# A change to a kernel

A Trainium2 kernel in Tile for eight cores. Each change is traced through the code before it is run; then its result is given, and at the end why.

## The inputs

From the reference program:

~~~python
D_MODEL = 1024
BATCH = 1
SEQ = 1024
DEPTH = 2
HEAD_DIM = 64
GRID_W = 64
RMS_EPS = 1e-6
NEG = -1e30
A_HEADS = 8
B_HEADS = 8
DILATED_BRANCHES = ((128, 1), (512, 4), (2048, 16))
WIN_BLOCK = 128
NA_ROWS = 8
NA_COLS = 16
C_HEADS = 16
Q_LORA = 384
KV_LORA = 128
QK_NOPE = 64
QK_ROPE = 32
V_DIM = 64
ROPE_THETA = 10000.0
Q_BLOCK = 128
T5_BUCKETS = 32
T5_MAX_DIST = 1024
T5_HEADS = max(A_HEADS, C_HEADS)
D_FF = -(-8 * D_MODEL // (3 * 256)) * 256
N_EVEN = (DEPTH + 1) // 2
N_ODD = DEPTH // 2
kernel_name = "hybrid_dilated_natten_mla_encoder"
_drawn_inputs = setup_float32
def setup_float32(seed: int = 0) -> dict:
    key = jax.random.key(0)
    ks = jax.random.split(key, 20)
    f32 = jnp.float32
    def w(k, shape, fan_in):
        return jax.random.normal(k, shape, f32) * (fan_in ** -0.5)
    def gain(k, shape):
        return 1.0 + 0.01 * jax.random.normal(k, shape, f32)
    mix_a_b = (A_HEADS + B_HEADS) * HEAD_DIM
    return {
        "x": jax.random.normal(ks[0], (BATCH, SEQ, D_MODEL), f32),
        "t5_table": 0.1 * jax.random.normal(ks[1], (T5_BUCKETS, T5_HEADS), f32),
        "attn_norm": gain(ks[2], (DEPTH, D_MODEL)),
        "ffn_norm": gain(ks[3], (DEPTH, D_MODEL)),
        "even_w_in": w(ks[4], (N_EVEN, D_MODEL, 3 * mix_a_b), D_MODEL),
        "na_rpb": 0.1 * jax.random.normal(ks[5], (N_EVEN, B_HEADS, 2 * NA_ROWS - 1, 2 * NA_COLS - 1), f32),
        "even_w_out": w(ks[6], (N_EVEN, mix_a_b, D_MODEL), mix_a_b),
        "odd_w_in": w(ks[7], (N_ODD, D_MODEL, Q_LORA + KV_LORA + QK_ROPE), D_MODEL),
        "mla_q_norm": gain(ks[8], (N_ODD, Q_LORA)),
        "mla_w_uq": w(ks[9], (N_ODD, Q_LORA, C_HEADS * (QK_NOPE + QK_ROPE)), Q_LORA),
        "mla_kv_norm": gain(ks[10], (N_ODD, KV_LORA)),
        "mla_w_uk": w(ks[11], (N_ODD, KV_LORA, C_HEADS * QK_NOPE), KV_LORA),
        "mla_w_uv": w(ks[12], (N_ODD, KV_LORA, C_HEADS * V_DIM), KV_LORA),
        "odd_w_out": w(ks[13], (N_ODD, C_HEADS * V_DIM, D_MODEL), C_HEADS * V_DIM),
        "ffn_w_gate": w(ks[14], (DEPTH, D_MODEL, D_FF), D_MODEL),
        "ffn_w_up": w(ks[15], (DEPTH, D_MODEL, D_FF), D_MODEL),
        "ffn_w_down": w(ks[16], (DEPTH, D_FF, D_MODEL), D_FF),
        "final_norm": gain(ks[17], (D_MODEL,)),
    }
def setup_float32(seed=0):
    import zlib
    import numpy as np
    out = dict(_drawn_inputs(seed))
    spreads = {}
    factors = {'t5_table': 4.676,
     'attn_norm': 8.0,
     'ffn_norm': 5.646,
     'na_rpb': 4.706,
     'mla_q_norm': 8.0,
     'mla_kv_norm': 8.0,
     'final_norm': 5.748}
    for name, (base, spread) in spreads.items():
        noise = np.random.default_rng([zlib.crc32(name.encode()), seed]).standard_normal(out[name].shape)
        drawn = base * np.exp(spread * noise) if base else spread * noise
        out[name] = __import__('jax').numpy.asarray(drawn.astype(out[name].dtype))
    for name, factor in factors.items():
        out[name] = (out[name] * factor).astype(out[name].dtype)
    return out
def setup_inputs():
    return {k: jnp.asarray(v).astype(jnp.bfloat16) for k, v in setup_float32(0).items()}
~~~

## The kernel

This version passes the check below. Parts that the changes do not touch are left out, as marked.

~~~python
import math
from contextlib import ExitStack
import numpy as np
import concourse.bass as bass
from concourse import mybir
from concourse.masks import make_identity
from concourse.replica_groups import get_cc_xor_peer_info
BF = mybir.dt.bfloat16
FH = mybir.dt.float16
F32 = mybir.dt.float32
FR = mybir.dt.float32r
ALU = mybir.AluOpType
ACTF = mybir.ActivationFunctionType
GROUPS = [list(range(8))]
BIG = 60000.0
EPS = 1e-6
S = 1024
R1, R2 = 5, 6
def input_shard_spec():
    ax = ("core_a", "core_b", "hbm")
    return {
        "na_rpb": (None, ax, None, None),
        "mla_w_uq": (None, None, ax),
        "mla_w_uk": (None, None, ax),
        "mla_w_uv": (None, None, ax),
    }
def _bucket(rel):
    n = np.abs(rel)
    nf = np.maximum(n, 8).astype(np.float32)
    large = 8 + (np.log(nf / np.float32(8)) / np.float32(math.log(128)) * 8).astype(np.int32)
    large = np.minimum(large, 15)
    return np.where(rel > 0, 16, 0) + np.where(n < 8, n, large)
def _consts():
    rel = np.arange(2048) - 1023
    bk = _bucket(rel)
    oh = np.zeros((34, 2048), np.float16)
    oh[bk, np.arange(2048)] = -1.0
    a = np.abs(rel)
    cnt = (a <= 64).astype(int) + ((a <= 256) & (rel % 4 == 0)) + (rel % 16 == 0)
    cadd = np.where(cnt > 0, -np.log(np.maximum(cnt, 1)), BIG).astype(np.float32)
    oh[32] = cadd
    oh[33] = cadd - oh[32].astype(np.float32)
    c = np.arange(64)
    c0 = np.clip(c - 8, 0, 48)
    ok = (c[None] >= c0[:, None]) & (c[None] < c0[:, None] + 16)
    cm = np.where(ok, 0.0, BIG).astype(np.float32)
    cm = np.ascontiguousarray(np.concatenate([cm, cm], 0)[::-1])
    pos = np.arange(S, dtype=np.float32)
    fr = (10000.0 ** (-np.arange(0, 32, 2, dtype=np.float32) / 32)).astype(np.float32)
    ang = pos[:, None] * fr[None]
    cos, sin = np.cos(ang).astype(np.float32), np.sin(ang).astype(np.float32)
    ktab = np.concatenate([cos, cos, -sin, sin], 1).astype(np.float32)
    sc = -(96.0**-0.5)
    qtab = (sc * np.concatenate([cos, cos, -sin, sin], 1).T).astype(np.float32)
    return oh, cm, np.ascontiguousarray(ktab), np.ascontiguousarray(qtab)
def kernel(tc, ins, outs):
    nc = tc.nc
# ... lines 58 to 62 left out
    f_d = nc.dram_tensor("f_scratch", [3, 2048], FH)
    r_d = nc.dram_tensor("r_scratch", [15, 192], FH)
    x_d = ins["x"][0]
    out = outs[0]
    pid = nc.sync.partition_id()
    PE = mybir.EngineType.PE
    DVE = mybir.EngineType.DVE
    ACT = mybir.EngineType.Activation
    POOL = mybir.EngineType.Pool
    with ExitStack() as es:
        cst = es.enter_context(tc.sbuf_pool(name="cst", bufs=1))
        ring1 = es.enter_context(tc.sbuf_pool(name="ring1", bufs=R1))
        wk = es.enter_context(tc.sbuf_pool(name="wk", bufs=1))
        ps = es.enter_context(tc.psum_pool(name="ps", bufs=1))
        ph0 = ExitStack()
        p0 = ph0.enter_context(tc.sbuf_pool(name="p0", bufs=1))
        rot = {"a": 0}
        def ps_a(name, shape=(128, 2, 512)):
            rot["a"] ^= 1
            return ps.tile(list(shape), F32, tag=f"a{1 - rot['a']}", bufs=1, name=name)
        def ps_o(shape, name):
            return ps.tile(shape, F32, tag="o", bufs=2, name=name)
        def ps_t(shape, dt, name):
            return ps.tile(shape, dt, tag="t", bufs=2, name=name)
        g0b = cst.tile([128, 8], BF, name="g0b")
        nc.sync.dma_start(out=g0b[:], in_=ins["attn_norm"][0].rearrange("(c p) -> p c", p=128))
        wv = ins["even_w_in"][0].rearrange("(c p) (i h d) -> p c i h d", p=128, i=6, h=8)
        wraw = p0.tile([128, 8, 6, 64], BF, name="wraw")
        xown = cst.tile([128, 1024], BF, name="xown")
        nc.sync.dma_start(out=xown[:], in_=x_d[bass.ds(pid * 128, 128), :])
        def load_w(i, after=None):
            d = nc.sync.dma_start(out=wraw[:, :, i, :], in_=wv[:, :, i, bass.ds(pid, 1), :].rearrange("p c h d -> p c (h d)"))
            if after is not None:
                hold(d, after)
        def hold(d, after):
            tc.add_manual_dep(d.ins, after.ins.name, mybir.DependencyInfo(mybir.DependencyClass.Sync, mybir.DependencyReason.DATA), reason="pace")
        tb = cst.tile([34, 3], BF, name="tb")
        nc.gpsimd.memset(tb[32:34, 0:1], 1.0)
        nc.gpsimd.memset(tb[32:34, 1:3], 0.0)
        load_w(0)
        load_w(1)
        nc.sync.dma_start(out=tb[0:32, 0:1], in_=ins["t5_table"][:, bass.ds(pid, 1)])
        nc.sync.dma_start(out=tb[0:32, 1:3], in_=ins["t5_table"][:, bass.ds(pid * 2, 2)])
        oh = p0.tile([34, 2048], FH, tag="a4", name="oh")
        nc.gpsimd.dma_start(out=oh[:], in_=oh_d[:, :])
        rpb = p0.tile([15, 31], BF, name="rpb")
        nc.sync.dma_start(out=rpb[:], in_=ins["na_rpb"][0, 0])
        cm = cst.tile([128, 64], F32, name="cm")
        nc.sync.dma_start(out=cm[:], in_=cm_d[:, :])
        wtile = cst.tile([128, 512], BF, name="wtile")
        nc.vector.memset(wtile[:], 1.0)
        def warm(n):
            t = ps_t([128, 512], F32, "warm")
            for _ in range(n):
                nc.tensor.matmul(t[:], wtile[:, 0:128], wtile[:], start=True, stop=True)
        identb = cst.tile([128, 128], BF, name="identb")
        identh = cst.tile([128, 128], FH, name="identh")
        make_identity(nc, identb[:])
        nc.gpsimd.tensor_copy(identh[:], identb[:])
        identr = cst.tile([128, 128], FH, name="identr")
        nc.gpsimd.memset(identr[:], 0.0)
        nc.gpsimd.affine_select(out=identr[:], in_=identr[:], compare_op=ALU.not_equal, fill=1.0, base=-127, pattern=[[1, 128]], channel_multiplier=1)
        nhalf = cst.tile([128, 8], F32, name="nhalf")
        nc.gpsimd.memset(nhalf[:], -0.5)
        g2 = cst.tile([128, 8, 2, 1], F32, name="g2")
        def prstd(dst, ms, add):
            t = wk.tile([128, 1], F32, tag="pw", bufs=3, name="pw")
            nc.gpsimd.tensor_scalar(t[:], ms, add, None, ALU.add)
            nc.gpsimd.tensor_tensor(dst, t[:], nhalf[:, 0:1], ALU.pow)
        sqj = wk.tile([128, 1024], BF, tag="sqj", name="sqj")
        ssq_own = cst.tile([128, 1], F32, name="ssq_own")
        GW = [512, 512, 512, 512, 512, 256]
        DR = [8, 8, 6]
        NRING = R1 + R2
        plan, W, ring = [], {}, {"issued": 0, "done": 0}
        ring2 = []
        ALLP = slice(0, 128)
        def pump(limit=99, after=None):
            n = 0
            while ring["issued"] < len(plan) and ring["issued"] - ring["done"] < NRING and n < limit:
                i = ring["issued"]
                if i % NRING >= R1 and not ring2:
                    return
                key, shape, parts = plan[i]
                if i % NRING < R1:
                    t = ring1.tile([128, 4096], BF, tag="w", name=f"w{i}")
                else:
                    t = ring2[-1].tile([128, 4096], BF, tag="w2", bufs=R2, name=f"w{i}")
                w = t[:, 0:shape[0] * shape[1]].rearrange("p (a b) -> p a b", a=shape[0])
                for pp_, src in parts:
                    d = nc.sync.dma_start(out=w[pp_], in_=src)
                    if after is not None:
                        tc.add_manual_dep(d.ins, after.ins.name, mybir.DependencyInfo(mybir.DependencyClass.Sync, mybir.DependencyReason.DATA), reason="pace")
                W[key] = w
                ring["issued"] += 1
                n += 1
        def pump_to(total):
            pump(max(0, total - ring["issued"]))
        for l in range(2):
# ... lines 162 to 171 left out
            wu = ins["ffn_w_up"][l].rearrange("(c p) f -> p c f", p=128)
            wd = ins["ffn_w_down"][l].rearrange("(f p) n -> p f n", p=128)
            o = 0
            for i, n in enumerate(GW):
                plan.append((("g", l, i), (8, n), [(ALLP, wg[:, :, o:o + n])]))
                plan.append((("u", l, i), (8, n), [(ALLP, wu[:, :, o:o + n])]))
                o += n
            for half in range(2):
                o = 0
                for i, n in enumerate(DR):
                    plan.append((("d", l, half, i), (n, 512), [(ALLP, wd[:, o:o + n, half * 512:half * 512 + 512])]))
                    o += n
        xT = p0.tile([128, 8, 8, 128], FR, name="xT")
        xTo = p0.tile([128, 8, 128], FR, name="xTo")
        xTb = xT[:].bitcast(BF)
        wqk = p0.tile([128, 2, 8, 128], FR, name="wqk")
        wvh = p0.tile([128, 8, 2, 64], FH, name="wvh")
        qk = [ps_a("qkA")]
        A, B = slice(0, 64), slice(64, 128)
        def fold(h, c):
            ks = slice(2 * c, 2 * c + 2)
            nc.vector.tensor_tensor(wqk[:, h, ks, :].rearrange("p k (i d) -> p k i d", i=2), wraw[:, ks, 3 * h:3 * h + 2, :], g2[:, ks].to_broadcast([128, 2, 2, 64]), ALU.mult)
        def qk_mm(h, hf, dst):
            for kc in range(8):
                nc.tensor.matmul(dst, wqk[:, h, kc, :], xT[:, hf * 4:hf * 4 + 4, kc, :], start=(kc == 0), stop=(kc == 7))
        f_sb = p0.tile([3, 2048], FH, tag="c4", name="f_sb")
        vs = cst.tile([128, 8, 2, 65], FH, tag="v", name="vs")
        nc.gpsimd.memset(vs[:, :, :, 64:65], 1.0)
        es.enter_context(tc.manual_schedule(engines={PE, DVE, ACT, POOL}))
        nc.vector.tensor_scalar(g2[:, :, 0, 0], g0b[:], -0.125, None, ALU.mult)
        nc.vector.tensor_copy(g2[:, :, 1, 0], g0b[:])
        warm(11)
        strips = [cst.tile([128, 1920], FH, name=f"strip{i}") for i in range(3)]
        def bias_mm(i):
            fp = ps_o([128, 512], "fp")
            nc.tensor.matmul(fp[0:3, :], tb[:], oh[:, i * 512:(i + 1) * 512], start=True, stop=True)
            nc.scalar.copy(f_sb[:, i * 512:(i + 1) * 512], fp[0:3, :])
        rst_all = cst.tile([128, 8, 1], F32, name="rst_all")
        rst_own = cst.tile([128, 1], F32, name="rst_own")
        for half in range(2):
            tp = ps_t([128, 4, 128], BF, "tp")
            for c in range(4):
                kc = half * 4 + c
                nc.tensor.transpose(tp[:, c, :], xown[:, kc * 128:kc * 128 + 128], identb[:])
            if half == 0:
                nc.vector.tensor_copy(xTo[:, 0:4, :], tp[:])
            else:
                gate = nc.scalar.copy(xTo[:, 4:8, :], tp[:])
        nc.scalar.activation(sqj[:], xown[:], ACTF.Square, scale=1.0 / 32.0, accum_out=ssq_own[:])
        for i in (2, 5, 3, 4):
            load_w(i, gate)
        for c in range(4):
            fold(0, c)
        with tc.collective(replica_groups=GROUPS, shared_outs=[xT[:], rst_all[:]], sems=2) as cc:
            inc0 = cc.remote_dma_broadcast_einops(xT[:], xTo[:], remote_sem=cc.sems[0], repeat="R p c f -> S p R c f")
            prstd(rst_own[:], ssq_own[:], EPS)
            inc1 = cc.remote_dma_broadcast_einops(rst_all[:], rst_own[:], remote_sem=cc.sems[1], repeat="R p f -> S p R f")
            cc.wait_inc(cc.sems[0], inc0, acquire=[xT[:]])
            cc.wait_inc(cc.sems[1], inc1, acquire=[rst_all[:]])
        for i in range(4):
            bias_mm(i)
        nc.sync.dma_start(out=f_d[:, :], in_=f_sb[:])
        nc.sync.dma_start(out=strips[0][:], in_=bass.AP(f_d, 0, [[1, 128], [1, 1920]]))
        warm(4)
        rsp = cst.tile([128, 2, 8], BF, name="rsp")
        nc.gpsimd.tensor_copy(rsp[:, 0, :], rst_all[:, :, 0])
        nc.gpsimd.tensor_tensor(rsp[:, 1, :], rst_all[:, :, 0], rsp[:, 0, :], ALU.subtract)
        rstb = p0.tile([128, 1024], F32, name="rstb")
        qk_mm(0, 0, qk[0][:, 0, :])
        for i in range(2):
            bp = ps_o([128, 512], "bp")
            for j in range(4):
                for e in range(2):
                    nc.tensor.matmul(bp[:, j * 128:(j + 1) * 128], rsp[:, e, i * 4 + j:i * 4 + j + 1].to_broadcast([128, 128]), identb[:], start=(e == 0), stop=(e == 1))
            nc.scalar.copy(rstb[:, i * 512:(i + 1) * 512], bp[:])
        qk_mm(0, 1, qk[0][:, 1, :])
        for j in range(4):
            fold(1, j)
        rp = p0.tile([15, 192], FH, name="rp")
        nc.gpsimd.memset(rp[:], 0.0)
        nc.gpsimd.tensor_scalar(rp[:, 80:111], rpb[:], -1.0, None, ALU.mult)
        nc.sync.dma_start(out=r_d[:, :], in_=rp[:])
        sb_ = cst.tile([128, 16, 64], FH, name="sb_")
        nc.gpsimd.memset(sb_[64:128, 15, :], BIG)
        nc.gpsimd.memset(sb_[0:64, 0, :], BIG)
        rsrc = bass.AP(r_d, 32, [[1, 64], [192, 15], [1, 64]])
        nc.sync.dma_start(out=sb_[64:128, 0:15, :], in_=rsrc)
        nc.sync.dma_start(out=sb_[0:64, 1:16, :], in_=rsrc)
        sbi = cst.tile([128, 10, 64], FH, name="sbi")
        def strip_b():
            nc.gpsimd.tensor_tensor(sb_[0:64, 1:16], sb_[0:64, 1:16], cm[0:64, None, :].to_broadcast([64, 15, 64]), ALU.add)
            nc.gpsimd.tensor_tensor(sb_[64:128, 0:15], sb_[64:128, 0:15], cm[64:128, None, :].to_broadcast([64, 15, 64]), ALU.add)
            nc.gpsimd.tensor_copy(sbi[:], sb_[:, 3:13, :])
            nc.gpsimd.memset(sbi[64:128, 8, :], BIG)
            nc.gpsimd.memset(sbi[0:64, 0, :], BIG)
            nc.gpsimd.memset(sbi[:, 9, :], BIG)
        def rev(ap):
            n = ap.shape[1] // 128
            return bass.AP(ap.tensor, ap.offset + 127, [list(ap.ap[0]), [128, n], [-1, 128]])
        qst = [cst.tile([128, 1024], BF, tag=f"q{h}", name=f"qst{h}") for h in range(2)]
        khs = [cst.tile([128, 1024], BF, tag=f"k{h}", name=f"khs{h}") for h in range(2)]
        kls = [cst.tile([128, 1024], BF, tag=f"kl{h}", name=f"kls{h}") for h in range(2)]
        def t128(ap):
            return ap.rearrange("p (a b) -> p a b", b=128)
        qkf = {}
        def split_a(h, hf, src):
            cs = slice(hf * 512, hf * 512 + 512)
            f = qkf[h, hf] = p0.tile([128, 512], F32, name=f"qkf{h}{hf}")
            nc.vector.tensor_tensor(f[:], src, rstb[:, cs], ALU.mult)
            nc.scalar.copy(khs[h][B, cs], f[B])
            nc.scalar.copy(rev(qst[h][A, cs]), t128(f[A]))
        def split_k(eng, h, hf):
            cs = slice(hf * 512, hf * 512 + 512)
            nc.gpsimd.tensor_copy(khs[h][A, cs], khs[h][B, cs])
            eng.tensor_tensor(kls[h][B, cs], qkf[h, hf][B], khs[h][B, cs], ALU.subtract)
            nc.gpsimd.tensor_copy(kls[h][A, cs], kls[h][B, cs])
        def split_q(eng, h, hf):
            cs = slice(hf * 512, hf * 512 + 512)
            eng.tensor_tensor(rev(qst[h][B, cs]), t128(qkf[h, hf][A]), rev(qst[h][A, cs]), ALU.subtract)
        def v_proj(i):
            vp = ps_o([128, 4, 2, 64], "vp")
            for j in range(4):
                r = i * 4 + j
                for kc in range(8):
                    nc.tensor.matmul(vp[:, j], xTb[:, r, kc, 1::2], wvh[:, kc, :, :], start=(kc == 0), stop=(kc == 7))
            for j in range(4):
                r = i * 4 + j
                nc.scalar.activation(vs[:, r, :, 0:64], vp[:, j], ACTF.Copy, scale=rst_all[:, r, :])
        split_a(0, 0, qk[0][:, 0, :])
        split_k(nc.vector, 0, 0)
        split_q(nc.vector, 0, 0)
        split_a(0, 1, qk[0][:, 1, :])
        split_k(nc.vector, 0, 1)
        nc.gpsimd.tensor_tensor(wvh[:], wraw[:, :, 2::3, :], g2[:, :, 1:2].to_broadcast([128, 8, 2, 64]), ALU.mult)
        qkb = [ps_t([128, 512], F32, f"qkb{i}") for i in range(2)]
        qk_mm(1, 0, qkb[0][:])
        for i in (1, 2):
            nc.sync.dma_start(out=strips[i][:], in_=bass.AP(f_d, i * 2048, [[1, 128], [1, 1920]]))
        def mid0(i):
            if i == 0:
                qk_mm(1, 1, qkb[1][:])
                strip_b()
            elif i < 3:
                v_proj(i - 1)
        def end0(i):
            if i < 2:
                split_a(1, i, qkb[i][:])
                split_k(nc.gpsimd, 1, i)
            elif i == 2:
                split_q(nc.vector, 0, 1)
                split_q(nc.gpsimd, 1, 0)
                split_q(nc.gpsimd, 1, 1)
            elif i == 6:
                open_p1()
        gains = {}
        def load_gain(key, ap):
            g = cst.tile([128, 1024], BF, name=f"gain_{key}")
            nc.sync.dma_start(out=g[:], in_=ap.rearrange("(o n) -> o n", o=1).to_broadcast([128, 1024]))
            gains[key] = g
        gq = cst.tile([128, 4], BF, name="gq")
        kt = cst.tile([128, 64], F32, name="kt")
        L1 = {}
        def open_p1():
            ph0.close()
            p1 = es.enter_context(tc.sbuf_pool(name="p1", bufs=1, reuse_waits="tile"))
            ring2.append(p1)
            L1["w1"] = p1.tile([128, 8, 544], BF, name="w1")
            L1["wuq"] = p1.tile([128, 3, 2, 128], BF, name="wuq")
            L1["wuk"] = p1.tile([128, 128], BF, name="wuk")
            L1["wuv"] = p1.tile([128, 128], BF, name="wuv")
            L1["qt"] = p1.tile([128, 1024], F32, name="qt")
            L1["GK"] = p1.tile([128, 8, 2, 128], FH, name="GK")
            L1["GQ"] = p1.tile([128, 8, 3, 128], FH, name="GQ")
            pump_to(8)
            nc.gpsimd.memset(L1["qt"][0:64, :], -(96.0 ** -0.5))
        def load_l1():
            nc.sync.dma_start(out=L1["w1"][:], in_=ins["odd_w_in"][0].rearrange("(c p) n -> p c n", p=128))
            uqv = ins["mla_w_uq"][0].rearrange("(c p) (h n) -> p c h n", p=128, h=2)
            for c in range(3):
                nc.sync.dma_start(out=L1["wuq"][:, c, :, 0:96], in_=uqv[:, c])
                nc.sync.dma_start(out=L1["wuq"][:, c, :, 96:112], in_=uqv[:, c, :, 80:96])
                nc.sync.dma_start(out=L1["wuq"][:, c, :, 112:128], in_=uqv[:, c, :, 64:80])
            nc.sync.dma_start(out=L1["wuk"][:], in_=ins["mla_w_uk"][0])
            nc.sync.dma_start(out=L1["wuv"][:], in_=ins["mla_w_uv"][0])
            nc.sync.dma_start(out=gq[:, 0:3], in_=ins["mla_q_norm"][0].rearrange("(c p) -> p c", p=128))
            nc.sync.dma_start(out=gq[:, 3:4], in_=ins["mla_kv_norm"][0].rearrange("(c p) -> p c", p=128))
            nc.sync.dma_start(out=kt[:], in_=ktab_d[bass.ds(pid * 128, 128), :])
            nc.sync.dma_start(out=L1["qt"][64:128, :], in_=qtab_d[:, :])
            load_gain("a1", ins["attn_norm"][1])
        load_gain("f0", ins["ffn_norm"][0])
        pump()
        def attention(ot, units, mid=None, end=None):
            oall = {}
            def stage1(u):
                w = u["w"]
                sp = ps.tile([128, 2, 512], F32, tag=u["slot"], bufs=1, name="s")
                spf = sp[:].rearrange("p a b -> p (a b)")
                u["scores"](spf)
                sb = wk.tile([128, 1024], F32, tag="sbs", bufs=3, name="sbs")
                nm = wk.tile([128, 1], F32, tag="nm", bufs=4, name="nm")
                nc.vector.tensor_tensor_reduce(sb[:, 0:w], spf[:, 0:w], u["strip"], 1.0, 3.0e38, ALU.add, ALU.min, nm[:])
                u["sb"], u["nm"] = sb, nm
            def stage1b(u):
                w = u["w"]
                p = wk.tile([128, 1024], FH, tag="p", bufs=3, name="p")
                nc.scalar.activation(p[:, 0:w], u["sb"][:, 0:w], ACTF.Exp, bias=u["nm"][:], scale=-1.0)
                u["p"] = p
            def stage2(u):
                nk = u["w"] // 128
                pt = ps_t([128, 8, 128], FH, "pt")
                for c in range(nk):
                    nc.tensor.transpose(pt[:, c, :], u["p"][:, c * 128:(c + 1) * 128], identh[:])
                pts = wk.tile([128, 8, 128], FH, tag="pts", bufs=3, name="pts")
                if u["evac"] == "v":
                    nc.vector.tensor_copy(pts[:, 0:nk, :], pt[:, 0:nk, :])
                else:
                    nc.scalar.copy(pts[:, 0:nk, :], pt[:, 0:nk, :])
                u["pts"] = pts
            def stage3(u):
                nk = u["w"] // 128
                t, h = u["t"], u["h"]
                if t not in oall:
                    oall[t] = wk.tile([128, 2, 64], FH, tag="oall", bufs=9, name="oall")
                op = ps_o([128, 65], "op")
                for c in range(nk):
                    nc.tensor.matmul(op[:], u["pts"][:, c, :], u["v"](c), start=(c == 0), stop=(c == nk - 1))
                rd = wk.tile([128, 1], F32, tag="rd", bufs=4, name="rd")
                nc.vector.reciprocal(rd[:], op[:, 64:65])
                if u["norm"] == "a":
                    nc.scalar.activation(oall[t][:, h, :], op[:, 0:64], ACTF.Copy, scale=rd[:])
                else:
                    nc.vector.tensor_scalar(oall[t][:, h, :], op[:, 0:64], rd[:], None, ALU.mult)
            def stage4(u):
                if u["h"] == 1:
                    tq = ps_o([128, 128], "tq")
                    nc.tensor.matmul(tq[:], oall[u["t"]][:].rearrange("p a d -> p (a d)"), identr[:], start=True, stop=True)
                    nc.scalar.copy(ot[:, u["t"], :], tq[:])
            n = len(units)
            for i in range(n + 4):
# ... lines 411 to 424 left out
        def exchange(ot, got):
            with tc.collective(replica_groups=GROUPS, shared_outs=[got[:]], sems=1) as cc:
                inc = cc.remote_dma_broadcast_einops(got[:], ot[:], remote_sem=cc.sems[0], rearrange="R p S f -> S p R f")
                cc.wait_inc(cc.sems[0], inc, acquire=[got[:]])
        NB = [(0, 512, 7), (0, 512, 5)] + [(128 * t - 256, 640, None) for t in range(2, 6)] + [(512, 512, 3), (512, 512, 1)]
        def units0(t):
            qs = slice(t * 128, (t + 1) * 128)
            def mk(h, k0, w, strip, evac):
                def scores(sp):
                    for a0 in range(0, w, 512):
                        n = min(512, w - a0)
                        nc.tensor.matmul(sp[:, a0:a0 + n], qst[h][:, qs], khs[h][:, k0 + a0:k0 + a0 + n], start=True, stop=False)
                        nc.tensor.matmul(sp[:, a0:a0 + n], qst[h][:, qs], kls[h][:, k0 + a0:k0 + a0 + n], start=False, stop=True)
                return dict(t=t, h=h, w=w, scores=scores, strip=strip, norm="av"[h], v=lambda c: vs[:, k0 // 128 + c, h, :], evac=evac)
            off = 896 - 128 * t
            k0, w, jr = NB[t]
            sB = sbi[:].rearrange("p a b -> p (a b)") if jr is None else sb_[:, jr:jr + 8, :].rearrange("p a b -> p (a b)")
            return mk(0, 0, 1024, strips[0][:, off:off + 1024], "vvavvavv"[t]), mk(1, k0, w, sB, "va"[t % 2])
        ot0 = cst.tile([128, 8, 128], FH, tag="ot", name="ot0")
        un = [units0(t) for t in range(8)]
        order0 = [un[t][h] for h in range(2) for t in range(8)]
        for i, u in enumerate(order0):
            u["slot"] = f"a{i % 2}"
        attention(ot0, order0, mid0, end0)
        got0 = cst.tile([128, 8, 128], FH, tag="got", name="got0")
        warm(5)
        exchange(ot0, got0)
        PIECES = [(0, 512), (512, 384), (896, 128)]
        def residual(dst, psum, resid, gain, i, st):
            o, n = PIECES[i]
            cs = slice(o, o + n)
            nc.vector.tensor_tensor(dst[:, cs], psum, resid[:, cs], ALU.add)
            j = wk.tile([128, 512], BF, tag="sqj", name="sqj2")
            nc.scalar.activation(j[:, 0:n], dst[:, cs], ACTF.Square, scale=1.0 / 32.0, accum_out=st["ssq"][:, i:i + 1])
            nc.vector.tensor_tensor(st["xg"][:, cs], dst[:, cs], gain[:, cs], ALU.mult)
            if i == 1:
                nc.vector.tensor_scalar(st["ssq"][:, 3:4], st["ssq"][:, 0:1], st["ssq"][:, 1:2], EPS, ALU.add, ALU.add)
        def norm_state():
            xg = wk.tile([128, 1024], F32, tag="sbs", bufs=3, name="xg")
            ssq = wk.tile([128, 4], F32, tag="ssq", bufs=2, name="ssq")
            return dict(xg=xg, ssq=ssq)
        def out_proj(got, l, resid, gain, name):
            x1 = cst.tile([128, 1024], F32, tag="xres", bufs=2, name=name)
# ... lines 468 to 479 left out
        def norm_rows(st, dst):
            r = wk.tile([128, 1], F32, tag="nr", bufs=2, name="nr")
            prstd(r[:], st["ssq"][:, 2:3], st["ssq"][:, 3:4])
            nc.vector.tensor_scalar(dst[:, 0:640], st["xg"][:, 0:640], r[:], None, ALU.mult)
            nc.scalar.activation(dst[:, 640:1024], st["xg"][:, 640:1024], ACTF.Copy, scale=r[:])
        def transpose_rows(h, name):
            hT = wk.tile([128, 8, 128], FH, tag="hT", name=name)
            for half in range(2):
                tp = ps_t([128, 4, 128], FH, "htp")
                for c in range(4):
                    cc_ = half * 4 + c
                    nc.tensor.transpose(tp[:, c, :], h[:, cc_ * 128:(cc_ + 1) * 128], identh[:])
                if half == 0:
                    nc.vector.tensor_copy(hT[:, 0:4, :], tp[:])
                else:
                    nc.scalar.copy(hT[:, 4:8, :], tp[:])
            return hT
        fin = {}
        def ffn(x1, st1, l, name, pump_ok, next_gain):
            h = wk.tile([128, 1024], FH, tag="h", name="hff")
            norm_rows(st1, h)
            hT = transpose_rows(h, "hTf")
            aT = wk.tile([128, 22, 128], FH, tag="aT", name="aT")
            f0 = 0
            for gi, n in enumerate(GW):
# ... lines 505 to 511 left out
                sg = wk.tile([128, 4, 128], F32, tag="sbs", bufs=3, name="sg")
# ... lines 513 to 517 left out
            if l == 1:
                for nm_, n in (("N", 3), ("F", 4)):
                    fin[nm_] = ring1.tile([128, n, 1024], BF, tag="w", name=f"fin{nm_}")
                    nc.gpsimd.memset(fin[nm_][:], 0.0)
            x2 = cst.tile([128, 1024], F32, tag="xres", bufs=2, name=name)
# ... lines 523 to 540 left out
        h = wk.tile([128, 1024], FH, tag="h", name="h1")
# ... lines 542 to 544 left out
        dmy = wk.tile([128, 1], F32, name="dmy")
# ... lines 546 to 553 left out
        ssc = wk.tile([128, 2], F32, name="ssc")
        sq3 = wk.tile([128, 512], BF, tag="sqj", name="sqj3")
        nc.scalar.activation(sq3[:, 384:512], pB[:, 0:128], ACTF.Square, scale=128.0 ** -0.5, accum_out=ssc[:, 1:2])
        rc = wk.tile([128, 2], F32, name="rc")
        prstd(rc[:, 1:2], ssc[:, 1:2], EPS)
        cn = wk.tile([128, 640], FH, name="cn")
        nc.gpsimd.memset(cn[:, 512:576], 0.0)
        ka = wk.tile([128, 64], F32, name="ka")
# ... lines 562 to 569 left out
        G = wk.tile([128, 5, 128], FH, name="G")
        nc.gpsimd.memset(G[:, 4, :], 0.0)
        tp = ps_t([128, 5, 128], FH, "ctp")
# ... lines 573 to 577 left out
        for c in range(3):
            nc.tensor.transpose(tp[:, c, :], cn[:, c * 128:(c + 1) * 128], identh[:])
        nc.vector.tensor_tensor(G[:, 0:3, :], tp[:, 0:3, :], gq[:, 0:3, None].to_broadcast([128, 3, 128]), ALU.mult)
        warm(8)
        GK, GQ = L1["GK"], L1["GQ"]
        v1 = cst.tile([128, 8, 2, 65], FH, tag="v", name="v1")
        nc.gpsimd.memset(v1[:, :, :, 64:65], 1.0)
        with tc.collective(replica_groups=GROUPS, shared_outs=[GK[:], GQ[:]], sems=2) as cc:
            inc0 = cc.remote_dma_broadcast_einops(GK[:], G[:, 3:5, :], remote_sem=cc.sems[0], repeat="R p c f -> S p R c f")
            inc1 = cc.remote_dma_broadcast_einops(GQ[:], G[:, 0:3, :], remote_sem=cc.sems[1], repeat="R p c f -> S p R c f")
            cc.wait_inc(cc.sems[0], inc0, acquire=[GK[:]])
            cc.wait_inc(cc.sems[1], inc1, acquire=[GQ[:]])
        qT = [cst.tile([128, 1024], FH, tag=f"q{h}", name=f"qT{h}") for h in range(2)]
        kT = [cst.tile([128, 1024], FH, tag=f"k{h}", name=f"kT{h}") for h in range(2)]
        for hf in range(2):
            cs = slice(hf * 512, hf * 512 + 512)
            rs = slice(hf * 4, hf * 4 + 4)
            kp = ps_a("kp", (128, 4, 128))
            nc.tensor.matmul(kp[:], L1["wuk"][:], GK[:, rs, 0, :], start=True, stop=True)
            kpf = kp[:].rearrange("p a b -> p (a b)")
            nc.scalar.copy(kT[0][0:64, cs], kpf[0:64])
            nc.vector.tensor_copy(kT[1][0:64, cs], kpf[64:128])
            nc.gpsimd.tensor_copy(kT[0][64:128, cs], GK[64:128, rs, 1, :])
            nc.gpsimd.tensor_copy(kT[1][64:128, cs], GK[64:128, rs, 1, :])
        def v_mm(i):
            vp = ps_o([128, 4, 2, 64], "vp1")
            for j in range(4):
                nc.tensor.matmul(vp[:, j], GK[:, i * 4 + j, 0, :], L1["wuv"][:], start=True, stop=True)
            nc.scalar.copy(v1[:, i * 4:i * 4 + 4, :, 0:64], vp[:])
        def q_mm(hh, hf, slot):
            cs = slice(hf * 512, hf * 512 + 512)
            rs = slice(hf * 4, hf * 4 + 4)
            qp = ps.tile([128, 4, 128], F32, tag=slot, bufs=1 if slot[0] == "a" else 2, name="qp")
            for c in range(3):
                mm = nc.tensor.matmul(qp[:], L1["wuq"][:, c, hh, :], GQ[:, rs, c, :], start=(c == 0), stop=(c == 2))
            nc.vector.tensor_tensor(rev(qT[hh][:, cs]), qp[:], L1["qt"][:, cs].rearrange("p (a b) -> p a b", b=128), ALU.mult)
            return mm
# ... lines 615 to 618 left out
        pump(after=first)
        load_gain("f1", ins["ffn_norm"][1])
        load_gain("fin", ins["final_norm"])
        def hook1(i):
            if i == 3:
                q_mm(0, 1, "t")
            elif i == 4:
                q_mm(1, 1, "t")
        def mk1(t, h, evac):
            qs = slice(t * 128, (t + 1) * 128)
            off = 896 - 128 * t
            def scores(sp):
                for hf in range(2):
                    cs = slice(hf * 512, hf * 512 + 512)
                    nc.tensor.matmul(sp[:, cs], qT[h][:, qs], kT[h][:, cs], start=True, stop=True)
            return dict(t=t, h=h, w=1024, scores=scores, strip=strips[1 + h][:, off:off + 1024], v=lambda c: v1[:, c, h, :], evac=evac, norm="av"[h], slot=f"a{h}")
        ot1 = cst.tile([128, 8, 128], FH, tag="ot", name="ot1")
# ... lines 636 to 640 left out
        got1 = cst.tile([128, 8, 128], FH, tag="got", name="got1")
# ... lines 642 to 646 left out
        ob = wk.tile([128, 1024], BF, tag="h", name="ob")
# ... lines 648 to 651 left out
        def route(base, r):
            return get_cc_xor_peer_info(base + r, r)
        with tc.collective(replica_groups=GROUPS, shared_outs=[finN[:], finF[:]], sems=2) as cc:
            for arm in tc.SwitchCoreId([mybir.EngineType.Pool], n=128):
                rank = arm.logical % 8
                base = arm.logical - rank
                if rank == 0:
                    cc.wait_entry_barrier(synchronizes=[])
                    for i, (buf, rs) in enumerate(((finN, range(1, 4)), (finF, range(4, 8)))):
                        n = sum(bin(route(base, r).peer_dma_mask).count("1") for r in rs)
                        cc.wait_inc(cc.sems[i], n, acquire=[buf[:]])
                else:
                    to = route(base, rank)
# ... lines 665 to 669 left out
~~~

## The check

Each version is built for the chip and then run in the instruction-level simulator with its race detector on. The run must end, and the outputs must be finite and agree with the reference within bounds. A version can fail by a data race, a semaphore race, a deadlock, NaN or inf, wrong values, a read of memory that it has not written, or a refusal by the build. The simulator fills memory that was never written with NaN and refuses most reads of bytes that still belong to an earlier tile. Tile gives a tile its slot at its first write; tiles of one tag take their slots in the order in which the code first writes them, while other ready work may be reordered; a deadlock over slots is found when the kernel is built.

## Change 1, to the kernel above

~~~diff
--- before.py
+++ after.py
@@ -44,7 +44,7 @@
     c0 = np.clip(c - 8, 0, 48)
     ok = (c[None] >= c0[:, None]) & (c[None] < c0[:, None] + 16)
     cm = np.where(ok, 0.0, BIG).astype(np.float32)
-    cm = np.ascontiguousarray(np.concatenate([cm, cm], 0)[::-1])
+    cm = np.ascontiguousarray(np.concatenate([cm, cm], 0)[::-1].astype(np.float16))
     pos = np.arange(S, dtype=np.float32)
     fr = (10000.0 ** (-np.arange(0, 32, 2, dtype=np.float32) / 32)).astype(np.float32)
     ang = pos[:, None] * fr[None]
@@ -99,15 +99,24 @@
         tb = cst.tile([34, 3], BF, name="tb")
         nc.gpsimd.memset(tb[32:34, 0:1], 1.0)
         nc.gpsimd.memset(tb[32:34, 1:3], 0.0)
+        rpb = p0.tile([15, 31], BF, name="rpb")
+        nc.sync.dma_start(out=rpb[:], in_=ins["na_rpb"][0, 0])
+        nc.sync.dma_start(out=tb[0:32, 0:1], in_=ins["t5_table"][:, bass.ds(pid, 1)])
+        nc.sync.dma_start(out=tb[0:32, 1:3], in_=ins["t5_table"][:, bass.ds(pid * 2, 2)])
+        xch = [p0.tile([128, 2, 1024], BF, name=f"xch{c}") for c in range(4)]
+        def load_x(c, after=None):
+            d = nc.sync.dma_start(out=xch[c][:], in_=x_d[c * 256:(c + 1) * 256, :].rearrange("(j p) d -> p j d", p=128))
+            if after is not None:
+                hold(d, after)
         load_w(0)
         load_w(1)
-        nc.sync.dma_start(out=tb[0:32, 0:1], in_=ins["t5_table"][:, bass.ds(pid, 1)])
-        nc.sync.dma_start(out=tb[0:32, 1:3], in_=ins["t5_table"][:, bass.ds(pid * 2, 2)])
-        oh = p0.tile([34, 2048], FH, tag="a4", name="oh")
+        load_x(0)
+        load_w(3)
+        load_w(4)
+        load_x(1)
+        oh = wk.tile([34, 2048], FH, tag="sbs", bufs=3, name="oh")
         nc.gpsimd.dma_start(out=oh[:], in_=oh_d[:, :])
-        rpb = p0.tile([15, 31], BF, name="rpb")
-        nc.sync.dma_start(out=rpb[:], in_=ins["na_rpb"][0, 0])
-        cm = cst.tile([128, 64], F32, name="cm")
+        cm = cst.tile([128, 64], FH, name="cm")
         nc.sync.dma_start(out=cm[:], in_=cm_d[:, :])
         wtile = cst.tile([128, 512], BF, name="wtile")
         nc.vector.memset(wtile[:], 1.0)
@@ -181,20 +190,14 @@
                 for i, n in enumerate(DR):
                     plan.append((("d", l, half, i), (n, 512), [(ALLP, wd[:, o:o + n, half * 512:half * 512 + 512])]))
                     o += n
-        xT = p0.tile([128, 8, 8, 128], FR, name="xT")
-        xTo = p0.tile([128, 8, 128], FR, name="xTo")
+        xT = p0.tile([128, 8, 1024], FR, name="xT")
         xTb = xT[:].bitcast(BF)
         wqk = p0.tile([128, 2, 8, 128], FR, name="wqk")
         wvh = p0.tile([128, 8, 2, 64], FH, name="wvh")
-        qk = [ps_a("qkA")]
         A, B = slice(0, 64), slice(64, 128)
-        def fold(h, c):
-            ks = slice(2 * c, 2 * c + 2)
-            nc.vector.tensor_tensor(wqk[:, h, ks, :].rearrange("p k (i d) -> p k i d", i=2), wraw[:, ks, 3 * h:3 * h + 2, :], g2[:, ks].to_broadcast([128, 2, 2, 64]), ALU.mult)
-        def qk_mm(h, hf, dst):
-            for kc in range(8):
-                nc.tensor.matmul(dst, wqk[:, h, kc, :], xT[:, hf * 4:hf * 4 + 4, kc, :], start=(kc == 0), stop=(kc == 7))
-        f_sb = p0.tile([3, 2048], FH, tag="c4", name="f_sb")
+        def fold(eng, h):
+            eng.tensor_tensor(wqk[:, h].rearrange("p k (i d) -> p k i d", i=2), wraw[:, :, 3 * h:3 * h + 2, :], g2[:].to_broadcast([128, 8, 2, 64]), ALU.mult)
+        f_sb = wk.tile([3, 2048], FH, tag="sbs", bufs=3, name="f_sb")
         vs = cst.tile([128, 8, 2, 65], FH, tag="v", name="vs")
         nc.gpsimd.memset(vs[:, :, :, 64:65], 1.0)
         es.enter_context(tc.manual_schedule(engines={PE, DVE, ACT, POOL}))
@@ -208,45 +211,6 @@
             nc.scalar.copy(f_sb[:, i * 512:(i + 1) * 512], fp[0:3, :])
         rst_all = cst.tile([128, 8, 1], F32, name="rst_all")
         rst_own = cst.tile([128, 1], F32, name="rst_own")
-        for half in range(2):
-            tp = ps_t([128, 4, 128], BF, "tp")
-            for c in range(4):
-                kc = half * 4 + c
-                nc.tensor.transpose(tp[:, c, :], xown[:, kc * 128:kc * 128 + 128], identb[:])
-            if half == 0:
-                nc.vector.tensor_copy(xTo[:, 0:4, :], tp[:])
-            else:
-                gate = nc.scalar.copy(xTo[:, 4:8, :], tp[:])
-        nc.scalar.activation(sqj[:], xown[:], ACTF.Square, scale=1.0 / 32.0, accum_out=ssq_own[:])
-        for i in (2, 5, 3, 4):
-            load_w(i, gate)
-        for c in range(4):
-            fold(0, c)
-        with tc.collective(replica_groups=GROUPS, shared_outs=[xT[:], rst_all[:]], sems=2) as cc:
-            inc0 = cc.remote_dma_broadcast_einops(xT[:], xTo[:], remote_sem=cc.sems[0], repeat="R p c f -> S p R c f")
-            prstd(rst_own[:], ssq_own[:], EPS)
-            inc1 = cc.remote_dma_broadcast_einops(rst_all[:], rst_own[:], remote_sem=cc.sems[1], repeat="R p f -> S p R f")
-            cc.wait_inc(cc.sems[0], inc0, acquire=[xT[:]])
-            cc.wait_inc(cc.sems[1], inc1, acquire=[rst_all[:]])
-        for i in range(4):
-            bias_mm(i)
-        nc.sync.dma_start(out=f_d[:, :], in_=f_sb[:])
-        nc.sync.dma_start(out=strips[0][:], in_=bass.AP(f_d, 0, [[1, 128], [1, 1920]]))
-        warm(4)
-        rsp = cst.tile([128, 2, 8], BF, name="rsp")
-        nc.gpsimd.tensor_copy(rsp[:, 0, :], rst_all[:, :, 0])
-        nc.gpsimd.tensor_tensor(rsp[:, 1, :], rst_all[:, :, 0], rsp[:, 0, :], ALU.subtract)
-        rstb = p0.tile([128, 1024], F32, name="rstb")
-        qk_mm(0, 0, qk[0][:, 0, :])
-        for i in range(2):
-            bp = ps_o([128, 512], "bp")
-            for j in range(4):
-                for e in range(2):
-                    nc.tensor.matmul(bp[:, j * 128:(j + 1) * 128], rsp[:, e, i * 4 + j:i * 4 + j + 1].to_broadcast([128, 128]), identb[:], start=(e == 0), stop=(e == 1))
-            nc.scalar.copy(rstb[:, i * 512:(i + 1) * 512], bp[:])
-        qk_mm(0, 1, qk[0][:, 1, :])
-        for j in range(4):
-            fold(1, j)
         rp = p0.tile([15, 192], FH, name="rp")
         nc.gpsimd.memset(rp[:], 0.0)
         nc.gpsimd.tensor_scalar(rp[:, 80:111], rpb[:], -1.0, None, ALU.mult)
@@ -257,71 +221,116 @@
         rsrc = bass.AP(r_d, 32, [[1, 64], [192, 15], [1, 64]])
         nc.sync.dma_start(out=sb_[64:128, 0:15, :], in_=rsrc)
         nc.sync.dma_start(out=sb_[0:64, 1:16, :], in_=rsrc)
+        gate = nc.scalar.activation(sqj[:], xown[:], ACTF.Square, scale=1.0 / 32.0, accum_out=ssq_own[:])
+        prstd(rst_own[:], ssq_own[:], EPS)
+        with tc.collective(replica_groups=GROUPS, shared_outs=[rst_all[:]], sems=1) as cc:
+            inc = cc.remote_dma_broadcast_einops(rst_all[:], rst_own[:], remote_sem=cc.sems[0], repeat="R p f -> S p R f")
+            cc.wait_inc(cc.sems[0], inc, acquire=[rst_all[:]])
+        load_x(2, gate)
+        load_x(3, gate)
+        load_w(2, gate)
+        load_w(5, gate)
         sbi = cst.tile([128, 10, 64], FH, name="sbi")
         def strip_b():
-            nc.gpsimd.tensor_tensor(sb_[0:64, 1:16], sb_[0:64, 1:16], cm[0:64, None, :].to_broadcast([64, 15, 64]), ALU.add)
-            nc.gpsimd.tensor_tensor(sb_[64:128, 0:15], sb_[64:128, 0:15], cm[64:128, None, :].to_broadcast([64, 15, 64]), ALU.add)
-            nc.gpsimd.tensor_copy(sbi[:], sb_[:, 3:13, :])
-            nc.gpsimd.memset(sbi[64:128, 8, :], BIG)
-            nc.gpsimd.memset(sbi[0:64, 0, :], BIG)
-            nc.gpsimd.memset(sbi[:, 9, :], BIG)
+            nc.vector.tensor_tensor(sb_[0:64, 1:16], sb_[0:64, 1:16], cm[0:64, None, :].to_broadcast([64, 15, 64]), ALU.add)
+            nc.vector.tensor_tensor(sb_[64:128, 0:15], sb_[64:128, 0:15], cm[64:128, None, :].to_broadcast([64, 15, 64]), ALU.add)
+            nc.vector.tensor_copy(sbi[:], sb_[:, 3:13, :])
+            nc.vector.memset(sbi[64:128, 8, :], BIG)
+            nc.vector.memset(sbi[0:64, 0, :], BIG)
+            nc.vector.memset(sbi[:, 9, :], BIG)
         def rev(ap):
             n = ap.shape[1] // 128
             return bass.AP(ap.tensor, ap.offset + 127, [list(ap.ap[0]), [128, n], [-1, 128]])
-        qst = [cst.tile([128, 1024], BF, tag=f"q{h}", name=f"qst{h}") for h in range(2)]
-        khs = [cst.tile([128, 1024], BF, tag=f"k{h}", name=f"khs{h}") for h in range(2)]
-        kls = [cst.tile([128, 1024], BF, tag=f"kl{h}", name=f"kls{h}") for h in range(2)]
-        def t128(ap):
-            return ap.rearrange("p (a b) -> p a b", b=128)
-        qkf = {}
-        def split_a(h, hf, src):
-            cs = slice(hf * 512, hf * 512 + 512)
-            f = qkf[h, hf] = p0.tile([128, 512], F32, name=f"qkf{h}{hf}")
-            nc.vector.tensor_tensor(f[:], src, rstb[:, cs], ALU.mult)
-            nc.scalar.copy(khs[h][B, cs], f[B])
-            nc.scalar.copy(rev(qst[h][A, cs]), t128(f[A]))
-        def split_k(eng, h, hf):
-            cs = slice(hf * 512, hf * 512 + 512)
-            nc.gpsimd.tensor_copy(khs[h][A, cs], khs[h][B, cs])
-            eng.tensor_tensor(kls[h][B, cs], qkf[h, hf][B], khs[h][B, cs], ALU.subtract)
-            nc.gpsimd.tensor_copy(kls[h][A, cs], kls[h][B, cs])
-        def split_q(eng, h, hf):
-            cs = slice(hf * 512, hf * 512 + 512)
-            eng.tensor_tensor(rev(qst[h][B, cs]), t128(qkf[h, hf][A]), rev(qst[h][A, cs]), ALU.subtract)
-        def v_proj(i):
-            vp = ps_o([128, 4, 2, 64], "vp")
-            for j in range(4):
-                r = i * 4 + j
+        qst_ = cst.tile([128, 2, 1024], BF, tag="q", name="qst")
+        khs_ = cst.tile([128, 2, 1024], BF, tag="k", name="khs")
+        kls_ = cst.tile([128, 2, 1024], BF, name="kls")
+        qst, khs, kls = [qst_[:, h, :] for h in range(2)], [khs_[:, h, :] for h in range(2)], [kls_[:, h, :] for h in range(2)]
+        rstb = p0.tile([128, 1024], F32, name="rstb")
+        def rev2(ap):
+            return bass.AP(ap.tensor, ap.offset + 127, [list(ap.ap[0]), list(ap.ap[1]), [128, 2], [-1, 128]])
+        def xpose(c):
+            for g in range(2):
+                tp = ps_t([128, 4, 256], BF, "tp")
+                for k in range(4):
+                    for j in range(2):
+                        nc.tensor.transpose(tp[:, k, j * 128:(j + 1) * 128], xch[c][:, j, (4 * g + k) * 128:(4 * g + k + 1) * 128], identb[:])
+                dst = xT[:, 4 * g:4 * g + 4, c * 256:(c + 1) * 256]
+                if g == 0:
+                    nc.scalar.copy(dst, tp[:])
+                else:
+                    nc.vector.tensor_copy(dst, tp[:])
+        qkp = {}
+        def qk_mm(c, h):
+            if c not in qkp:
+                qkp[c] = ps_o([128, 2, 256], "qkp")
+            for kc in range(8):
+                nc.tensor.matmul(qkp[c][:, h, :], wqk[:, h, kc, :], xT[:, kc, c * 256:(c + 1) * 256], start=(kc == 0), stop=(kc == 7))
+        def v_mm0(c):
+            vp = ps_o([128, 2, 2, 64], "vp")
+            for j in range(2):
+                r = 2 * c + j
                 for kc in range(8):
-                    nc.tensor.matmul(vp[:, j], xTb[:, r, kc, 1::2], wvh[:, kc, :, :], start=(kc == 0), stop=(kc == 7))
-            for j in range(4):
-                r = i * 4 + j
-                nc.scalar.activation(vs[:, r, :, 0:64], vp[:, j], ACTF.Copy, scale=rst_all[:, r, :])
-        split_a(0, 0, qk[0][:, 0, :])
-        split_k(nc.vector, 0, 0)
-        split_q(nc.vector, 0, 0)
-        split_a(0, 1, qk[0][:, 1, :])
-        split_k(nc.vector, 0, 1)
+                    nc.tensor.matmul(vp[:, j], xTb[:, kc, r * 256 + 1:(r + 1) * 256:2], wvh[:, kc, :, :], start=(kc == 0), stop=(kc == 7))
+            nc.vector.tensor_tensor(vs[:, 2 * c:2 * c + 2, :, 0:64], vp[:], rst_all[:, 2 * c:2 * c + 2, :].unsqueeze(3).to_broadcast([128, 2, 2, 64]), ALU.mult)
+        def split(c):
+            cs = slice(c * 256, (c + 1) * 256)
+            f = p0.tile([128, 2, 256], F32, tag="qkf", bufs=2, name="qkf")
+            nc.vector.tensor_tensor(f[:], qkp[c][:], rstb[:, None, cs].to_broadcast([128, 2, 256]), ALU.mult)
+            nc.scalar.copy(khs_[B, :, cs], f[B])
+            nc.gpsimd.tensor_copy(khs_[A, :, cs], khs_[B, :, cs])
+            fq = f[A].rearrange("p h (t n) -> p h t n", n=128)
+            nc.scalar.copy(rev2(qst_[A, :, cs]), fq)
+            nc.vector.tensor_tensor(kls_[B, :, cs], f[B], khs_[B, :, cs], ALU.subtract)
+            nc.gpsimd.tensor_copy(kls_[A, :, cs], kls_[B, :, cs])
+            nc.gpsimd.tensor_tensor(rev2(qst_[B, :, cs]), fq, rev2(qst_[A, :, cs]), ALU.subtract)
+        rsp = cst.tile([128, 2, 8], BF, name="rsp")
+        def rst_rows():
+            nc.gpsimd.tensor_copy(rsp[:, 0, :], rst_all[:, :, 0])
+            nc.gpsimd.tensor_tensor(rsp[:, 1, :], rst_all[:, :, 0], rsp[:, 0, :], ALU.subtract)
+            for i in range(2):
+                bp = ps_o([128, 512], "bp")
+                for j in range(4):
+                    for e in range(2):
+                        nc.tensor.matmul(bp[:, j * 128:(j + 1) * 128], rsp[:, e, i * 4 + j:i * 4 + j + 1].to_broadcast([128, 128]), identb[:], start=(e == 0), stop=(e == 1))
+                nc.scalar.copy(rstb[:, i * 512:(i + 1) * 512], bp[:])
+        fold(nc.vector, 0)
+        xpose(0)
+        fold(nc.vector, 1)
+        bias_mm(0)
+        bias_mm(1)
+        bias_mm(2)
+        bias_mm(3)
+        nc.sync.dma_start(out=f_d[:, :], in_=f_sb[:])
+        for i in range(3):
+            nc.sync.dma_start(out=strips[i][:], in_=bass.AP(f_d, i * 2048, [[1, 128], [1, 1920]]))
+        rst_rows()
+        qk_mm(0, 0)
+        xpose(1)
+        qk_mm(0, 1)
+        split(0)
         nc.gpsimd.tensor_tensor(wvh[:], wraw[:, :, 2::3, :], g2[:, :, 1:2].to_broadcast([128, 8, 2, 64]), ALU.mult)
-        qkb = [ps_t([128, 512], F32, f"qkb{i}") for i in range(2)]
-        qk_mm(1, 0, qkb[0][:])
-        for i in (1, 2):
-            nc.sync.dma_start(out=strips[i][:], in_=bass.AP(f_d, i * 2048, [[1, 128], [1, 1920]]))
+        qk_mm(1, 0)
+        qk_mm(1, 1)
+        split(1)
+        xpose(2)
+        v_mm0(0)
+        strip_b()
+        v_mm0(1)
+        xpose(3)
         def mid0(i):
             if i == 0:
-                qk_mm(1, 1, qkb[1][:])
-                strip_b()
-            elif i < 3:
-                v_proj(i - 1)
+                qk_mm(2, 0)
+                qk_mm(2, 1)
+                split(2)
+            elif i == 1:
+                v_mm0(2)
+                qk_mm(3, 0)
+                qk_mm(3, 1)
+                split(3)
+            elif i == 2:
+                v_mm0(3)
         def end0(i):
-            if i < 2:
-                split_a(1, i, qkb[i][:])
-                split_k(nc.gpsimd, 1, i)
-            elif i == 2:
-                split_q(nc.vector, 0, 1)
-                split_q(nc.gpsimd, 1, 0)
-                split_q(nc.gpsimd, 1, 1)
-            elif i == 6:
+            if i == 4:
                 open_p1()
         gains = {}
         def load_gain(key, ap):
@@ -442,7 +451,7 @@
             return mk(0, 0, 1024, strips[0][:, off:off + 1024], "vvavvavv"[t]), mk(1, k0, w, sB, "va"[t % 2])
         ot0 = cst.tile([128, 8, 128], FH, tag="ot", name="ot0")
         un = [units0(t) for t in range(8)]
-        order0 = [un[t][h] for h in range(2) for t in range(8)]
+        order0 = [un[t][1] for t in range(4)] + [un[t][0] for t in range(8)] + [un[t][1] for t in range(4, 8)]
         for i, u in enumerate(order0):
             u["slot"] = f"a{i % 2}"
         attention(ot0, order0, mid0, end0)
@@ -587,8 +596,9 @@
             inc1 = cc.remote_dma_broadcast_einops(GQ[:], G[:, 0:3, :], remote_sem=cc.sems[1], repeat="R p c f -> S p R c f")
             cc.wait_inc(cc.sems[0], inc0, acquire=[GK[:]])
             cc.wait_inc(cc.sems[1], inc1, acquire=[GQ[:]])
-        qT = [cst.tile([128, 1024], FH, tag=f"q{h}", name=f"qT{h}") for h in range(2)]
-        kT = [cst.tile([128, 1024], FH, tag=f"k{h}", name=f"kT{h}") for h in range(2)]
+        qT_ = cst.tile([128, 2, 1024], FH, tag="q", name="qT")
+        kT_ = cst.tile([128, 2, 1024], FH, tag="k", name="kT")
+        qT, kT = [qT_[:, h, :] for h in range(2)], [kT_[:, h, :] for h in range(2)]
         for hf in range(2):
             cs = slice(hf * 512, hf * 512 + 512)
             rs = slice(hf * 4, hf * 4 + 4)
~~~

### Trace

1. Diff, in order.
- `_consts`: `cm` becomes float16.
- Loads: `rpb` and `tb` move earlier. Four `xch` tiles [128,2,1024] BF and `load_x` are new. Weights load as 0,1,3,4, then 2,5. `oh` moves to `wk` tag `sbs`; SBUF `cm` becomes FH.
- `xT` becomes [128,8,1024] FR. `xTo` and `qk` go. `fold` takes an engine. `f_sb` moves to `sbs`.
- The x broadcast, `rsp`/`rstb` block and old `qk_mm` calls go. A one-semaphore collective carries `rst_all` only.
- `strip_b` moves to DVE. `qst_`, `khs_`, `kls_` are merged tiles. `xpose`, `qk_mm`, `v_mm0` and `split` work per 256-column chunk and `rst_rows` in two 512-column halves, with PSUM tags `t` and `o`.
- `mid0`/`end0` are rewritten; `open_p1` runs at i == 4.
- `order0`: h=1 for t=0..3, then h=0 for t=0..7, then h=1 for t=4..7.
- `qT_`, `kT_` are merged under tags `q`, `k`.

2. `cm` in fp16: 60000 lies below fp16's 65504. `sb_` rows take the bias plus `cm` once, while the rows memset to `BIG` (`sb_[0:64, 0]`, `sb_[64:128, 15]`) lie outside the added ranges 1:16 and 0:15. No 120000 arises. The declaration of `cm_d` is in left-out lines 58 to 62, so its dtype cannot be read.

3. Space in `p0`: `xch` adds 4 × 4096 = 16384 bytes per partition. Removed are `xTo` 4096, `oh` 4096, `f_sb` 4096, and `qkf` falls from 4 × 2048 to 2 × 2048, another 4096. The net is 0. In `cst`, `q`, `k` and `kl` keep their sums and `cm` shrinks. `oh` and `f_sb` are 4096 bytes each, equal to an `sbs` slot.

4. Do the `sbs` slots jam? `oh` is written first, `f_sb` second, and unit 0's `sb` third. `oh` is last read by `bias_mm(3)`, and `f_sb` by the DMA to `f_d`; both precede the attention and wait on no `sb`. Slots free up.

5. Loads and folds. `fold(·,0)` reads `wraw` 0:2 (loads 0 and 1); `fold(·,1)` reads 3:5 (loads 3 and 4); `wvh` reads `2::3`, which is 2 and 5, held on `gate`. `gate` is the Square activation on `xown`, which depends on none of these loads, so the hold closes no cycle. `xch[2]` and `xch[3]` are written by held loads before `xpose(2)` and `xpose(3)` use them.

6. `xpose`: `tp` is [128,4,256] BF = 2048 bytes, one bank. Each transpose writes 128 contiguous bf16, even in count and 4-byte aligned. ScalarE and VectorE read separate `tp` tiles. For `v_mm0`, `xTb` is [128,8,2048]; for r=7 the slice is 1793:2048:2, 128 elements, the upper halves of fp32 values that began as bf16. In bounds and exact.

7. `qk_mm`: two groups share a `qkp` bank, h=0 then h=1. Does the second `start=True` harm the first? The Trainium skill's PSUM page says it clears bits, not data, and the first group has ended at kc=7. For c=0, `xpose(1)` sits between and uses tag `t`. Closed by `stop=(kc == 7)`.

8. `o` slots in PE order: fp ×4, bp ×2, qkp0, qkp1, vp0, vp1, then qkp2, vp2, qkp3, vp3, and after them `op` and `tq`. Each has its evacuation right behind it (`split`, the `vs` write, `scalar.copy`). No held pair needs a third slot among printed lines.

9. `split`: `rev2` on `qst_[A, :, cs]` gives [64],[1024,2],[128,2],[-1,128], starting 127 in; last address for h=1 stays in the chunk. The Pool subtraction reads SBUF only, and the DVE `kls_` subtraction has both inputs at partition 64. `rstb` is written by `rst_rows` from `rst_all`, acquired by the collective's wait.

10. Does the new order have its keys in time? Units 0 and 1 need columns 0:512, from `split(0)` and `split(1)`. Unit 2 (t=2, k0=0, w=640) and unit 3 (to column 768) need chunk 2, split in `mid0(0)`. Unit 4 (t=0, h=0) needs all 1024; chunk 3 is split in `mid0(1)`. `v_mm0(3)` runs in `mid0(2)`, before any full-width stage 3 can follow. Sound.

11. What else relies on h=0 before h=1? `stage3` creates `oall[t]` on first meeting t and writes only `oall[t][:, h, :]`. `stage4` reads the whole tile:
`if u["h"] == 1:` then `nc.tensor.matmul(tq[:], oall[u["t"]][:].rearrange("p a d -> p (a d)"), identr[:], ...)`.
In the old order, units 0..7 were h=0, so both halves existed by each h=1 stage 4.

12. New order by hand. Unit 0 is t=0, h=1: its `stage3` creates `oall[0]` and writes `[:, 1, :]`, bytes 128:256. Its `stage4` passes the test and reads 0:256. Bytes 0:128 come from unit 4 (t=0, h=0). Could unit 4's `stage3` come first? The loop's calls are in left-out lines 411 to 424, but `range(n + 4)` fits a stage lag of up to four: unit 0's stage 4 falls at i=4, and unit 4's `stage3` follows about i=7. The same holds for t=1, 2, 3.

13. Does another line fill that half? No memset of `oall` is printed, and no hunk changes `stage4`. The tag `oall` has `bufs=9` in `wk`, and layer 0 makes eight tiles, so the first ones sit in slots never used before. For t=4..7, h=0 (units 8..11) precedes h=1 (units 12..15): a middle trip (t=5) and the last (t=7) are sound.

14. Could PE wait for the later write instead? PE follows its written order under `manual_schedule`, and dependencies follow traced accesses; unit 4's write is traced after the read, so it becomes a write-after-read. It can only land later. Nor does any h=0 unit run stage 4 again, so `ot0[:, 0:4, :]` is never rebuilt.

15. Later `qT_`, `kT_`: `rev(qT[hh][:, cs])` sees shape [128,512], n=4, and the [1,1024] run per head. Every score read of layer 0 precedes reuse of tags `q` and `k`. Closed.

16. Weighing: everything upstream except `cm_d`'s dtype closes on printed lines. The reordered attention makes unit 0's `stage4` read half of `oall[0]` before any write. It does not depend on a race or on timing; NaN in `ot0` would be its consequence. Forecast: a read of never-written memory, with the left-out loop body as the remaining doubt.

Verdict before the run: it reads memory that it has not written, or goes out of bounds (chance of passing: 4 in 100).

### Result

The version read memory that it had not written, or went out of bounds.

~~~text
concourse.bass_interp.WorkerFailure: Worker process crashed during simulation: 1 (exit code 1), 2 (exit code 1), 3 (exit code 1), 4 (exit code 1), 5 (exit code 1), 6 (exit code 1), 7 (exit code 1), 8 (exit code 1)
Worker 1 raised RuntimeError: Attempt to read data for sbuf tensor oall_577 (id: 71) accessed memory that's partially uninitialized
(The other workers' errors are in this exception's `raised`, and on stderr.)
~~~

## Trying a fix

Step 12: the partially uninitialized `oall_577` fits one of the tiles t=0..3, whose h=1 `stage4` precedes the h=0 write. A repair can form `tq` at each t's later unit. Changing the test in `stage4` does that and keeps the new `order0`.

~~~diff
--- before.py
+++ after.py
@@ -412,5 +412,5 @@
                     nc.vector.tensor_scalar(oall[t][:, h, :], op[:, 0:64], rd[:], None, ALU.mult)
             def stage4(u):
-                if u["h"] == 1:
+                if u is [v for v in units if v["t"] == u["t"]][-1]:
                     tq = ps_o([128, 128], "tq")
                     nc.tensor.matmul(tq[:], oall[u["t"]][:].rearrange("p a d -> p (a d)"), identr[:], start=True, stop=True)
~~~

For t=0..3 the test now picks units 4..7, for t=4..7 units 12..15, so both `stage3` writes precede each of the eight `tq` matmuls. `oall` still has eight tiles in nine slots, and every `ot0` column is written once. The left-out loop likely calls `stage4` for every unit. The chief risk is a race or wrong values further on, which the early stop hid; that weighs moderately. Chance of passing: 85 in 100.

The patched version passed the check.

The passing run confirms that with `tq` formed at each t's later unit, no unwritten bytes are read and the outputs agree; the patched version was not run on a chip. The patch cures the fault and keeps `order0`. It gives up only that the first four row blocks of `ot0` are formed at units 4..7 instead of at units 0..3. That the loop calls `stage4` for every unit was a guess at left-out lines, which the pass supports.

## Why change 1 failed

The rule is that a plain matmul's read needs every byte that it covers written earlier in the traced order, here both halves of the tile; it comes from the stated check, which fills unwritten memory with NaN and refuses such a read of it. Before the change, `order0` put all eight h=0 units ahead of the h=1 units, so `u["h"] == 1` also meant that both halves were there.

A chip (not run) would transpose leftover bytes into `ot0[:, 0:4, :]` and exchange them, and no later unit redoes those rows: harm.

The trace in hindsight. The forecast was right. Steps 11 to 13 decided it: the `h == 1` test, units 0 and 4 as the two halves of t=0, and no other writer of bytes 0:128. Step 14 closed the hope that the tile would wait for the later write. Recounted: the `p0` change is 16384 bytes added against 4 × 4096 removed, and the slice 1793:2048:2 has 128 elements. Step 12's lag (stage 4 at i=4, stage 3 of unit 4 about i=7) was inferred from `range(n + 4)`, since the loop calls are left out; the message does not give the exact iterations. The patched version, which alters only the test in `stage4`, passes, so neither `cm_d`'s dtype nor the PSUM slots stand in the way.

To carry over. When a change reorders work units, find every test that uses a unit's index as a stand-in for "the last part is done", and recheck it against the new order and against which parts of the shared tile are written by then.
